# A change to a kernel

A Trainium2 kernel in raw Bass. Each change is traced through the code before it is run; then its result is given, and at the end why.

## The inputs

From the reference program:

~~~python
D_MODEL = 1024
BATCH = 1
SEQ = 512
DEPTH = 2
A_HEADS = 4
A_HEAD_DIM = 128
D_A = A_HEADS * A_HEAD_DIM
CHUNK = 128
B_GROUPS = 4
D_B = D_MODEL - D_A
B_CONV = 3
D_IN_AB = 2 * D_A + 3 * D_B
D_RNN = D_MODEL
LRU_HEADS = 8
LRU_HEAD_DIM = D_RNN // LRU_HEADS
C_CONV = 4
LRU_C = 8.0
N_GROUPS = 4
EXPERTS_PER_GROUP = 8
N_EXPERTS = N_GROUPS * EXPERTS_PER_GROUP
TOP_K = 2
D_EXPERT = 512
MOE_BLOCK = 128
N_EVEN = (DEPTH + 1) // 2
N_ODD = DEPTH // 2
EPS = 1e-6
CHUNK_2 = 64
Q_BLOCK = 128
NEG = -1e30
FOX_HEADS = 4
FOX_DIM = 64
DIFF_HEADS = 4
DIFF_QK = 64
DIFF_V = 2 * DIFF_QK
MLA_HEADS = 4
MLA_NOPE = 64
MLA_ROPE = 32
MLA_V = 64
MLA_Q_RANK = 256
MLA_KV_RANK = 128
ROPE_THETA = 10000.0
D_FF = 2816
CONV_W = 3
MIX_WIDTH = FOX_HEADS * FOX_DIM + DIFF_HEADS * DIFF_V + MLA_HEADS * MLA_V
IN_COLS = sum(IN_SIZES)
_drawn_inputs = setup_inputs
def setup_inputs(seed=0):
    out = dict(first_inputs(seed))
    for name, value in second_inputs(seed + 1).items():
        if name != "x":
            out[name + "_2"] = value
    return out
def setup_inputs(seed=0):
    import zlib
    import numpy as np
    out = dict(_drawn_inputs(seed))
    spreads = {}
    factors = {'c_b_a': 8.0,
     'c_b_x': 7.112,
     'moe_b_rg': 4.892,
     'diff_norm_g_2': 4.125,
     'q_norm_g_2': 8.0,
     'kv_norm_g_2': 8.0,
     'ln2_g_2': 3.183,
     'conv_b_2': 3.207}
    for name, (base, spread) in spreads.items():
        noise = np.random.default_rng([zlib.crc32(name.encode()), seed]).standard_normal(out[name].shape)
        drawn = base * np.exp(spread * noise) if base else spread * noise
        out[name] = __import__('jax').numpy.asarray(drawn.astype(out[name].dtype))
    for name, factor in factors.items():
        out[name] = (out[name] * factor).astype(out[name].dtype)
    return out
~~~

## The kernel

This version passes the check below. Parts that the changes do not touch are left out, as marked.

~~~python
import math
from contextlib import ExitStack
import numpy as np
import concourse.bass as bass
from concourse import mybir
F32 = mybir.dt.float32
F32R = mybir.dt.float32r
BF16 = mybir.dt.bfloat16
I32 = mybir.dt.int32
ALU = mybir.AluOpType
ACT = mybir.ActivationFunctionType
AX = mybir.AxisListType.X
P = 128
T = 512
NT = T // P
D = 1024
KD = D // P
NE = 32
CAP = 64
EPS = 1e-6
NEG = -1e30
UNIT = 2048
NRAW = 4
NSPLIT = 6
NOVER = T // CAP - 1
LAG = 3
# ... lines 27 to 50 left out
class Engine:
# ... lines 52 to 56 left out
    def now(self):
        return (self.sem, self.n)
    def did(self, ins):
        ins.then_inc(self.sem, 1)
        self.n += 1
        return (self.sem, self.n)
    def wait(self, *tokens):
        for sem, n in tokens:
            if n > self.seen.get(id(sem), 0):
                self.seen[id(sem)] = n
                self.e.wait_ge(sem, n)
class Banks:
    def __init__(self, nc):
        self.t = [nc.alloc_psum_tensor(f"ps{i}", [P, 512], F32) for i in range(8)]
        self.free = [()] * 8
        self.i = 7
    def take(self, pe):
        self.i = (self.i + 1) % 8
        pe.wait(*self.free[self.i])
# ... lines 76 to 78 left out
        self.key, self.parts, self.split, self.pool = key, parts, split, pool
        self.raw = self.width = self.arrived = None
        self.halves, self.slots, self.taken = [], [], ()
class Weights:
    def __init__(self, nc, SP, S, V, G):
        self.SP, self.S, self.V, self.G = SP, S, V, G
        self.raw = [nc.alloc_sbuf_tensor(f"raw{i}", [P, UNIT], F32) for i in range(NRAW)]
        self.hi = [nc.alloc_sbuf_tensor(f"whi{i}", [P, UNIT // 2], F32R) for i in range(NSPLIT)]
        self.lo = [nc.alloc_sbuf_tensor(f"wlo{i}", [P, UNIT // 2], F32R) for i in range(NSPLIT)]
# ... lines 88 to 93 left out
    def add(self, key, parts, split=True, pool=(False, True)):
        self.plan.append(Unit(key, parts, split, pool))
# ... lines 96 to 111 left out
        i, at = self.n_loaded % NRAW, 0
# ... lines 113 to 124 left out
        raw, hi, lo = self.raw[u.raw][:, h * w:h * w + w], self.hi[j][:, 0:w], self.lo[j][:, 0:w]
# ... lines 126 to 148 left out
def build(nc, A, pack, const, out, cap=CAP):
# ... lines 150 to 152 left out
def program(nc, A, pack, const, out):
    PE = Engine(nc, nc.tensor, "pe")
    V = Engine(nc, nc.vector, "dve")
    S = Engine(nc, nc.scalar, "act")
    G = Engine(nc, nc.gpsimd, "pool")
    SP = Engine(nc, nc.sync, "sp")
    banks = Banks(nc)
    W = Weights(nc, SP, S, V, G)
    dve, act, pool, pe = nc.vector, nc.scalar, nc.gpsimd, nc.tensor
    def sb(name, shape, dt=F32):
        return nc.alloc_sbuf_tensor(name, shape, dt)
    X = sb("X", [P, NT, D])
    CT = sb("CT", [P, NCONST])
    PK = sb("PK", [P, NPACK])
    SM = sb("SM", [P, 192])
    XR = sb("XR", [P, 4, 2])
    rbB = sb("rbB", [P, 2, 36])
    fgB = sb("fgB", [P, 2, 4])
    dnB = sb("dnB", [P, 2, 128])
# ... lines 172 to 177 stand in the diff
        count[0] += 1
        assert base + 4 * (off + int(np.prod(dims))) <= nc.sbuf_usable_end, (off, dims)
        return nc.alloc_sbuf_tensor_at(f"w{count[0]}_{off}", [P, *dims], dt, offset=base + 4 * off)
    def f32(ap):
        return ap.bitcast(F32)
    HTH = at(0, KD, T, dt=F32R)
    HTL = at(4096, KD, T, dt=F32R)
# ... lines 185 to 191 left out
    def join(*engines):
        for e in (PE, V, S, G):
# ... lines 194 to 200 stand in the diff
    for c in range(NT):
        nc.sync.dma_start(X[:, c, :], A["x"][0, P * c:P * c + P]).then_inc(s_x[c], 16)
# ... lines 203 to 205 left out
    smalls = [(fgB[:, :, :], A["fgate_b_2"].partition_broadcast(P)), (dnB[:, :, :], A["diff_norm_g_2"].partition_broadcast(P)),
              (rbB[:, :, 0:4], A["moe_b_rg"].partition_broadcast(P)),
              (rbB[:, :, 4:36], A["moe_b_re"].partition_broadcast(P))]
    for dst, src in smalls:
        nc.scalar.dma_start(dst, src).then_inc(s_in, 16)
# ... lines 211 to 213 left out
    def rstd(src, n, width, scratch_out, at, ready=()):
        for i in range(n):
            S.wait(*ready[i:i + 1])
            if ready:
                S.wait(*junk_free)
            t = S.did(act.activation(scratch_out(i), src(i), ACT.Square, accum_out=SM[:, at + i:at + i + 1]))
            if ready:
                junk_free[:] = [t]
        V.wait(t)
        t = V.did(dve.tensor_scalar(SM[:, at:at + n], SM[:, at:at + n], 1.0 / width, EPS, ALU.mult, ALU.add))
        S.wait(t)
        t = S.did(act.activation(SM[:, at:at + n], SM[:, at:at + n], ACT.Sqrt))
        V.wait(t)
        t = V.did(dve.reciprocal(SM[:, at:at + n], SM[:, at:at + n]))
        V.wait(t)
        return t
    def split_out(hi, lo, bank, gain, t):
        S.wait(t)
        t = S.did(act.activation(hi, bank, ACT.Copy if gain is None else ACT.Identity,
                                 scale=1.0 if gain is None else gain))
        V.wait(t)
        if gain is None:
            return V.did(dve.tensor_tensor(lo, bank, f32(hi), ALU.subtract))
        return V.did(dve.scalar_tensor_tensor(lo, bank, gain, f32(hi), ALU.mult, ALU.subtract))
    def to_features(src, nk, dst, gain, ready, rows=P, lo=None):
        PE.wait(*ready)
        done = []
        for k in range(nk):
            b, bank = banks.take(PE)
            for c in range(NT):
                i = pe.transpose(bank[0:rows, P * c:P * c + P], src(c, k), ident)
            t = PE.did(i)
            g = None if gain is None else gain(k)
            if lo is not None:
                t = split_out(dst(k), lo(k), bank[0:rows, :], g, t)
            elif k % 2:
                V.wait(t)
                if g is None:
                    t = V.did(dve.tensor_copy(dst(k), bank[0:rows, :]))
                else:
                    t = V.did(dve.tensor_scalar(dst(k), bank[0:rows, :], g, None, ALU.mult))
            else:
                S.wait(t)
                t = S.did(act.activation(dst(k), bank[0:rows, :], ACT.Copy if g is None else ACT.Identity,
                                         scale=1.0 if g is None else g))
            banks.free[b] = (t,)
            done.append(t)
        return done
    def hth(k):
        return HTH[:, k, :]
    def htl(k):
        return HTL[:, k, :]
    def norm_features(gain, xn):
# ... lines 267 to 275 stand in the diff
        k0 = 0
        for si, (ui, nk, h) in enumerate(steps):
            if h == 0:
                unit = W.take((key, ui))
            if between and h == 0:
                between(ui)
            PE.wait(*ready[k0:k0 + nk])
            hi, lo, there = unit.halves[h]
            PE.wait(*there)
            hi, lo = (w.rearrange("p (k n) -> p k n", k=nk) for w in (hi, lo))
            end = si == len(steps) - 1
            ts = []
            for o, (b, bank) in zip(outs, bs):
                for k in range(nk):
                    for pi, (wp, ap) in enumerate(((hi, a[0]), (hi, a[1]), (lo, a[0]))):
                        first = si == 0 and k == 0 and pi == 0
                        last = end and k == nk - 1 and pi == 2
                        if feature:
                            ins = pe.matmul(bank[:, :], wp[:, k, P * o:P * o + P], ap(k0 + k), start=first, stop=last)
                        else:
                            ins = pe.matmul(bank[:, 0:width], ap(k0 + k)[:, P * o:P * o + P], wp[:, k, :],
                                            start=first, stop=last)
                if end:
                    ts.append(PE.did(ins))
                    if o == outs[-1]:
                        W.done(unit, h, ts[-1])
            if end:
                for o, (b, bank), t in zip(outs, bs, ts):
                    banks.free[b] = (evac(o, bank, t),)
            else:
                W.done(unit, h, PE.did(ins))
            k0 += nk
    HALF = (4, 4)
    ALL4 = (0, 1, 2, 3)
    H = (hth, htl)
# ... lines 311 to 319 stand in the diff
            x = X[:, c, 512 * n:512 * n + 512]
            x_written[c] = V.did(dve.tensor_tensor(x, bank[:, :], x, ALU.add))
            return x_written[c]
# ... lines 323 to 332 stand in the diff
        V.wait(t)
        t = V.did(dve.tensor_tensor(z, z, src, ALU.min))
        S.wait(t)
        t = S.did(act.activation(z, z, ACT.Exp))
# ... lines 337 to 339 left out
        t = V.did(dve.reciprocal(s, s))
# ... lines 341 to 354 left out
        V.wait(t)
        t = V.did(dve.scalar_tensor_tensor(dst, q, -2.0, z, ALU.mult, ALU.add))
# ... lines 357 to 365 stand in the diff
        GB = at(12288, 4, 512)
        GC = at(14336, 4, 512)
        CV = at(16384, 4, 512)
        YA = at(18432, 4, 512)
        WS = at(20480, 4, 128)
        WT = at(20992, 4, 128)
        lnB = at(21504, 512)[:, :]
        XN = at(12288, 4, 1024)
        s_ws = nc.alloc_semaphore("s_ws")
# ... lines 375 to 405 stand in the diff
        def ev2(m, bank, t):
# ... lines 407 to 415 stand in the diff
            t = V.did(dve.tensor_scalar(y, g, col("b_conv_w", 8 + m), None, ALU.mult))
            for j in (1, 0):
                d = 2 - j
                V.wait(t)
                t = V.did(dve.scalar_tensor_tensor(y[:, d:T], g[:, 0:T - d], col("b_conv_w", 4 * j + m), y[:, d:T],
                                                   ALU.mult, ALU.add))
# ... lines 422 to 428 stand in the diff
            i = pe.transpose(bank[:, P * h:P * h + P], WS[:, h, :], ident)
# ... lines 430 to 436 stand in the diff
                                 start=True, stop=True))
            V.wait(t)
# ... lines 439 to 461 stand in the diff
        hready = norm_features(lambda k: col("norm_mix_g", 8 + k), at(12288, 4, 1024))
        lam = cols("c_lambda", 0, 8)
# ... lines 464 to 469 stand in the diff
            def ev(o, bank, t, s=s):
                m = 4 * s + o
                y, g = XC[:, m, :], XT[:, m % 4, :]
                S.wait(*r_xt[m % 4])
                tb = scopy(g, bank[:, :], t)
                V.wait(tb)
                t = V.did(dve.tensor_scalar(y, g, col("c_conv_w", 24 + m), col("c_conv_b", m), ALU.mult, ALU.add))
                for j in (2, 1, 0):
                    d = 3 - j
                    V.wait(t)
                    t = V.did(dve.scalar_tensor_tensor(y[:, d:T], g[:, 0:T - d], col("c_conv_w", 8 * j + m), y[:, d:T],
                                                       ALU.mult, ALU.add))
                r_xt[m % 4] = (t,)
# ... lines 483 to 545 stand in the diff
        def rows(w, u):
            return [(4, 512, w[512 * u:512 * u + 512].rearrange("(k p) n -> p k n", p=P))]
        for e in range(NE + 1):
            if e < NE:
                for u in range(2):
                    W.add(("g", layer, e, u), rows(wg[e], u), pool=POOL_G[u])
                for u in range(2):
                    W.add(("u", layer, e, u), rows(wu[e], u), pool=POOL_U[u])
# ... lines 554 to 557 left out
    def moe(layer):
        HB = [at(2048 * j, 4, 1024, dt=BF16) for j in range(3)]
        HF = at(8192, 4, 1024)
        HTF = at(12288, KD, T)
# ... lines 562 to 565 left out
        nc.scalar.dma_start(gB[:, :], A["norm_ffn_g"][layer].partition_broadcast(P)).then_inc(s_wr, 16)
        nc.scalar.dma_start(WR[:, :, 0:4], A["moe_w_rg"][layer].rearrange("(k p) n -> p k n", p=P)).then_inc(s_wr, 16)
        nc.scalar.dma_start(WR[:, :, 4:36], A["moe_w_re"][layer].rearrange("(k p) n -> p k n", p=P)).then_inc(s_wr, 16)
        rstd(lambda c: X[:, c, :], NT, D, lambda c: junk[:, :], 0, x_written)
        V.wait((s_wr, 48))
        ths = [V.did(dve.scalar_tensor_tensor(HF[:, c, :], X[:, c, :], SM[:, c:c + 1], gB[:, :], ALU.mult, ALU.mult))
               for c in range(NT)]
        hready = to_features(lambda c, k: HF[:, c, P * k:P * k + P], KD, lambda k: HTF[:, k, :], None, ths)
        for j in range(2):
            for c in range(NT):
                S.wait(ths[c])
                t = S.did(act.activation(HB[j][:, c, :], HF[:, c, :], ACT.Copy))
                V.wait(t, *hready)
                dst = HF if j == 0 else HB[2]
# ... lines 580 to 605 left out
        GC_ = [scs[:, 13, 2:3], scs[:, 14, 2:3]]
        EI = XR[:, 2 * layer, 0:1].bitcast(I32)
        NI = XR[:, 2 * layer + 1, 0:1].bitcast(I32)
        PE.wait((s_wr, 48), *hready)
        b, bank = banks.take(PE)
# ... lines 611 to 624 left out
        banks.free[b] = (t,)
# ... lines 626 to 636 left out
        V.wait(S.did(act.activation(GE, GE, ACT.Exp)))
# ... lines 638 to 650 left out
        V.wait(S.did(act.activation(ed, ed, ACT.Exp)))
# ... lines 652 to 664 left out
        PE.wait(V.now())
        b, bank = banks.take(PE)
# ... lines 667 to 677 left out
        banks.free[b] = (t,)
# ... lines 679 to 685 left out
        ST = [at(17408, 512, dt=F32R), at(17920, 512, dt=F32R)]
        XG = [at(8192, 2, 8, P, dt=F32R), at(10240, 2, 8, P, dt=F32R)]
        YH = [at(12288, 1024, dt=F32R), at(14336, 1024, dt=F32R)]
        YL = [at(13312, 1024, dt=F32R), at(15360, 1024, dt=F32R)]
# ... lines 690 to 694 left out
        YT = [at(22528, 512), at(23040, 512)]
        YF = at(23552, 1024)
        PE.wait(*h_split, V.now())
        S.wait(PE.now(), V.now())
        G.wait(V.now())
        V.wait(V.now(), S.now(), PE.now())
# ... lines 701 to 711 left out
        def gather(p, j, ready):
            u = p % 2
            PE.wait(ready)
# ... lines 715 to 735 left out
        def slots(p, ready):
            u = p % 2
            PE.wait(ready)
# ... lines 739 to 749 left out
            V.wait(ts, *r_gp[u])
# ... lines 751 to 772 left out
        def evacuate(dst, b, bank, t, free):
            S.wait(t, *free)
# ... lines 775 to 798 left out
        def contract(e, ready, between):
            u, h = e % 2, e % 2
            PE.wait(ready)
# ... lines 802 to 817 left out
            for n in range(2):
# ... lines 819 to 821 left out
                V.wait(ta, *r_yf[0])
# ... lines 823 to 827 left out
        def weigh(p, ready, tgate):
            u = p % 2
            S.wait(tgate, *ready, *r_y[u])
            ta = S.did(act.activation(YH[u][:, :], YF[:, :], ACT.Identity, scale=GC_[u]))
            V.wait(ta)
# ... lines 833 to 836 left out
        def combine(t, ready, c):
            PE.wait(*ready)
# ... lines 839 to 859 left out
        PE.wait(V.now())
# ... lines 861 to 871 left out
        picked, tw, gu, ys, sl, xs = {}, {}, {}, {}, {}, {}
# ... lines 873 to 919 left out
        with nc.If(nblocks > 0):
            s_w, s_l = s_loop_w, s_loop
            nc.sync.wait_ge(*PE.now())
            with nc.Fori(0, nblocks):
                n = [0]
                def step(eng, ins):
                    ins.then_inc(s_l, 1)
# ... lines 927 to 1018 left out
    s_loop_w = nc.alloc_semaphore("s_loop_w")
# ... lines 1020 to 1028 stand in the diff
        O = at(8192, 4, 1024)
        XN = at(8192, 4, 1024)
        PBT = at(12288, LAG + 1, 512)
        PB = [PBT[:, j, :] for j in range(LAG + 1)]
# ... lines 1033 to 1062 stand in the diff
        V.wait(S.now())
# ... lines 1064 to 1069 stand in the diff
        raw, _, there = unit.halves[0]
        wq = raw[:, 0:768].rearrange("p (k n) -> p k n", k=2)
# ... lines 1072 to 1074 left out
        for c in range(NT):
            b, bank = banks.take(PE)
            for k in range(2):
                ins = pe.matmul(bank[:, 0:384], CTT[:, k, P * c:P * c + P], wq[:, k, :], start=(k == 0), stop=(k == 1))
# ... lines 1079 to 1091 stand in the diff
                V.did(dve.tensor_tensor(x1, x1, cos[:, c, :], ALU.mult))
                t = V.did(dve.tensor_tensor(x2, x2, cos[:, c, :], ALU.mult))
                V.wait(t)
                V.did(dve.tensor_tensor(x1, x1, a, ALU.subtract))
# ... lines 1096 to 1117 stand in the diff
        turns = [0]
        def scores(m, job):
            qc, q, k, vals, dv, scale, bias, finish = job
            n = P * (qc + 1)
            mx, sm = AT[:, m % 8:m % 8 + 1], AT[:, 8 + m % 8:9 + m % 8]
            if callable(bias):
                bias = bias()
# ... lines 1125 to 1135 left out
        def turn(m, job, t):
# ... lines 1137 to 1141 left out
            for j in range(qc + 1):
                ins = pe.transpose(bank[:, P * j:P * j + P], PB[u][:, P * j:P * j + P], ident)
# ... lines 1144 to 1152 left out
        def values(m, job, tc, tr_):
            qc, q, k, vals, dv, scale, bias, finish = job
# ... lines 1155 to 1157 left out
            for j in range(qc + 1):
                ins = pe.matmul(bank[:, 0:dv], PTB[w_][:, P * j:P * j + P], vals(j), start=(j == 0), stop=(j == qc))
            t = PE.did(ins)
            r_pt[w_] = (t,)
            V.wait(tr_, t)
            banks.free[b] = (finish(bank, AT[:, 8 + m % 8:9 + m % 8]),)
        def to_o(dst):
# ... lines 1165 to 1176 stand in the diff
                    values(*second[m - LAG - 1])
            turns[0] += nj
        mask = cst("mask")
        PE.wait(S.now(), V.now())
        V.wait(PE.now())
        S.wait(PE.now())
        jobs = []
# ... lines 1184 to 1199 stand in the diff
                u = (NT * h + qc) % 4
                def alibi(h=h, fresh=(qc == BLOCKS[0])):
                    w_ = h % 2
                    if fresh:
                        V.wait(V.now())
                        t = V.did(dve.scalar_tensor_tensor(BT[:, w_, :], cst("dist"), -slopes[h], mask, ALU.mult, ALU.add))
                        V.wait(t)
                bias = BT[:, h % 2, 512 - P * (qc + 1):512]
                vals = lambda j, h=h: DV[:, j, P * h:P * h + P]
                o = O[:, qc, 256 + P * h:384 + P * h]
                def f1(bank, sm, u=u):
                    return V.did(dve.tensor_scalar(O1B[:, u, :], bank[:, 0:128], sm, None, ALU.mult))
                def f2(bank, sm, u=u, o=o):
                    V.wait(nlam)
                    t = V.did(dve.tensor_tensor(sm, sm, LS[:, 3:4], ALU.mult))
                    V.wait(t)
                    return V.did(dve.scalar_tensor_tensor(o, bank[:, 0:128], sm, O1B[:, u, :], ALU.mult, ALU.add))
# ... lines 1217 to 1227 stand in the diff
        t = V.did(dve.tensor_tensor(LF, FV[:, :, 256:260], fgB[:, i, :].unsqueeze(1).to_broadcast([P, 4, 4]), ALU.add))
# ... lines 1229 to 1236 stand in the diff
                ins = pe.matmul(bank[:, 4 * c:4 * c + 4], cst("trii") if j == c else cst("ones"), LF[:, j, :],
                                start=(j == 0), stop=(j == c))
# ... lines 1239 to 1244 stand in the diff
            ins = pe.transpose(bank[0:4, P * c:P * c + P], CU[:, c, :], ident)
        V.wait(PE.did(ins))
        t = V.did(dve.tensor_copy(CROW[0:4, :], bank[0:4, :]))
        banks.free[b] = (t,)
        crow = t
        jobs = []
        PE.wait(S.now(), V.now())
        for h in range(4):
            for qc in BLOCKS:
                def fox_bias(h=h, qc=qc):
                    if qc == BLOCKS[0]:
# ... lines 1256 to 1259 left out
                        S.wait(t, S.now())
# ... lines 1261 to 1266 left out
                    tb = S.did(act.activation(BT[:, u, 0:n], NB[:, 0:n], ACT.Identity, bias=CU[:, qc, h:h + 1]))
                    G.wait(tb)
                    tb = G.did(pool.affine_select(out=BT[:, u, n - P:n], in_=BT[:, u, n - P:n], compare_op=ALU.is_ge,
                                                  fill=NEG, base=0, pattern=[[-1, 128]], channel_multiplier=1))
                    V.wait(tb)
                    r_bt[u] = ((V.sem, V.n + 1),)
                    return BT[:, u, 0:n]
                r = 64 * (h % 2)
                jobs.append((qc, FQK[r:r + 64, h // 2, P * qc:P * qc + P], FQK[r:r + 64, 2 + h // 2, :],
# ... lines 1276 to 1306 stand in the diff
        w, wd = A["w_up_2"][i], A["w_down_2"][i]
        for m0, groups in FFN_PARTS:
            m = m0
            for n in groups:
                plan_cols(("fg", i, m), w, P * m, P * n)
                plan_cols(("fu", i, m), w, 2816 + P * m, P * n)
# ... lines 1313 to 1319 left out
    def ffn(i):
# ... lines 1321 to 1324 left out
        XN = at(8192, 4, 1024)
        hready = norm_features(lambda k: col("ln2_g_2", 8 * i + k), XN)
        r_g = [()] * 4
        r_a = ()
        def conv(y, bank, f, t, free):
            S.wait(t, *free)
            t = S.did(act.activation(y, bank[:, :], ACT.Identity, bias=col("conv_b_2", 44 * i + f),
                                     scale=col("conv_w_2", 132 * i + 88 + f)))
# ... lines 1333 to 1338 left out
        for m0, groups in FFN_PARTS:
            m = m0
            aready = []
            for n in groups:
# ... lines 1343 to 1347 left out
                def ev_u(o, bank, t, m=m, m0=m0, r_a=r_a, aready=aready):
                    y = UU[:, o, :]
                    t = tb = conv(y, bank, 22 + m + o, t, r_g[o])
                    V.wait(t, *r_g[o])
                    t = V.did(dve.tensor_tensor(y, y, GG[:, o, :], ALU.mult))
                    S.wait(*r_a)
                    t = split_out(AH[:, m + o - m0, :], AL[:, m + o - m0, :], y, None, t)
                    r_g[o] = (t,)
                    aready.append(t)
                    return tb
# ... lines 1358 to 1366 left out
    def final_norm(g, dst):
# ... lines 1368 to 1370 left out
        nc.scalar.dma_start(gB, A[g].partition_broadcast(P)).then_inc(s_g, 16)
# ... lines 1372 to 1458 left out
~~~

## The check

Each version is built for the chip and then run in the instruction-level simulator with its race detector on. The run must end, and the outputs must be finite and agree with the reference within bounds. A version can fail by a data race, a semaphore race, a deadlock, NaN or inf, wrong values, a read of memory that it has not written, or a refusal by the build. The simulator fills memory that was never written with NaN and refuses most reads of bytes that still belong to an earlier tile.

## Change 1, to the kernel above

~~~diff
--- before.py
+++ after.py
@@ -172,6 +172,7 @@
     AT = sb("AT", [P, 16])
     sb_cum = sb("sb_cum", [P, 80])
     LS = sb("LS", [P, 4])
+    junk = sb("junk", [P, D], BF16)
     base = (nc.sbuf_base + 63) // 64 * 64
     count = [0]
     def at(off, *dims, dt=F32):
@@ -194,7 +195,6 @@
             e.wait(*(o.now() for o in (PE, V, S, G)))
     ident = cst("ident")
     junk_free = []
-    junk = sb("junk", [P, D], BF16)
     s_in = nc.alloc_semaphore("s_in")
     s_x = [nc.alloc_semaphore(f"s_x{c}") for c in range(NT)]
     s_c = nc.alloc_semaphore("s_c")
@@ -267,9 +267,9 @@
         rstd(lambda c: X[:, c, :], NT, D, lambda c: junk[:, :], 0, x_written)
         ts = [V.did(dve.tensor_scalar(xn[:, c, :], X[:, c, :], SM[:, c:c + 1], None, ALU.mult)) for c in range(NT)]
         return to_features(lambda c, k: xn[:, c, P * k:P * k + P], KD, hth, gain, ts, lo=htl)
-    def plan_cols(key, w, c0, n):
-        for u in range(2):
-            W.add((key, u), [(4, n, w[512 * u:512 * u + 512, c0:c0 + n].rearrange("(k p) n -> p k n", p=P))])
+    def plan_cols(key, w, c0, n, order=(0, 1)):
+        for j, u in enumerate(order):
+            W.add((key, j), [(4, n, w[512 * u:512 * u + 512, c0:c0 + n].rearrange("(k p) n -> p k n", p=P))])
     def dense(key, ks, outs, width, a, evac, ready, feature=False, between=None):
         bs = [banks.take(PE) for _ in outs]
         steps = [(ui, nk // 2, h) for ui, nk in enumerate(ks) for h in range(2)]
@@ -311,9 +311,9 @@
     def scopy(dst, src, t, func=ACT.Copy, **kw):
         S.wait(t)
         return S.did(act.activation(dst, src, func, **kw))
-    def plan_out(key, w):
+    def plan_out(key, w, order=(0, 1)):
         for n in range(2):
-            plan_cols((key, n), w, 512 * n, 512)
+            plan_cols((key, n), w, 512 * n, 512, order)
     def add_to_x(n):
         def evac(c, bank, t):
             V.wait(t)
@@ -323,10 +323,10 @@
         return evac
     def hush():
         quiet[:] = [V.now(), S.now(), PE.now()]
-    def project_out(key, a, ready):
+    def project_out(key, a, ready, between=None):
         hush()
         for n in range(2):
-            dense((key, n), HALF, ALL4, 512, a, add_to_x(n), ready)
+            dense((key, n), HALF, ALL4, 512, a, add_to_x(n), ready, between=None if n else between)
     def log_sigmoid(dst, src, z, s, q, ready):
         V.wait(*ready)
         t = V.did(dve.tensor_scalar(z, src, -1.0, None, ALU.mult))
@@ -357,9 +357,9 @@
         V.wait(t)
         return t
     def plan_ab():
-        for s in range(5):
+        for s in (2, 3, 4, 1, 0):
             plan_cols(("ab", s), A["ab_w_in"][0], 512 * s, 512)
-        plan_out("abo", A["ab_w_out"][0])
+        plan_out("abo", A["ab_w_out"][0], order=(1, 0))
     def mixer_ab():
         U = at(8192, 4, 512)
         VV = at(10240, 4, 512)
@@ -375,31 +375,6 @@
         nc.scalar.dma_start(WS[:, :, :], A["a_ws"][0].rearrange("h t s -> t h s")).then_inc(s_ws, 16)
         nc.scalar.dma_start(lnB, A["a_ln_g"][0].partition_broadcast(P)).then_inc(s_ws, 16)
         hready = norm_features(lambda k: col("norm_mix_g", k), XN)
-        dense(("ab", 0), HALF, ALL4, 512, H,
-              lambda c, bank, t: scopy(U[:, c, :], bank[:, :], t, ACT.Gelu_apprx_tanh), hready)
-        tv = []
-        def ev(c, bank, t):
-            S.wait(t)
-            t = S.did(act.activation(VV[:, c, :], bank[:, :], ACT.Gelu_apprx_tanh, accum_out=SM[:, 8 + c:9 + c]))
-            tv.append(t)
-            return t
-        dense(("ab", 1), HALF, ALL4, 512, H, ev, hready)
-        V.wait(tv[-1])
-        t = V.did(dve.tensor_scalar(SM[:, 8:12], SM[:, 8:12], 1.0 / 512, None, ALU.mult))
-        V.wait(t)
-        tc = []
-        for c in range(NT):
-            tc.append(V.did(dve.tensor_scalar(VV[:, c, :], VV[:, c, :], SM[:, 8 + c:9 + c], None, ALU.subtract)))
-        S.wait(tc[-1])
-        rstd(lambda c: VV[:, c, :], NT, 512, lambda c: CV[:, c, :], 12)
-        V.wait((s_ws, 32))
-        for c in range(NT):
-            vdone = V.did(dve.scalar_tensor_tensor(VV[:, c, :], VV[:, c, :], SM[:, 12 + c:13 + c], lnB,
-                                                   ALU.mult, ALU.mult))
-        G.wait((s_ws, 32))
-        for h in range(4):
-            tw = G.did(pool.affine_select(out=WS[:, h, :], in_=WS[:, h, :], compare_op=ALU.is_ge, fill=0.0, base=0,
-                                          pattern=[[-1, 128]], channel_multiplier=1))
         dense(("ab", 2), HALF, ALL4, 512, H, lambda m, bank, t: scopy(GB[:, m, :], bank[:, :], t), hready, True)
         dense(("ab", 3), HALF, ALL4, 512, H, lambda m, bank, t: scopy(GC[:, m, :], bank[:, :], t), hready, True)
         tg = S.now()
@@ -407,9 +382,9 @@
             V.wait(t, tg)
             return V.did(dve.tensor_tensor(GC[:, m, :], bank[:, :], GC[:, m, :], ALU.mult))
         dense(("ab", 4), HALF, ALL4, 512, H, ev2, hready, True)
-        projected = PE.now()
-        V.wait(V.now(), S.now())
-        S.wait(projected)
+        V.wait(V.now())
+        YCH = at(12288, 4, 512, dt=F32R)
+        YCL = at(14336, 4, 512, dt=F32R)
         yconv = []
         for m in range(4):
             g, y = GC[:, m, :], CV[:, m, :]
@@ -422,7 +397,11 @@
             V.wait(t)
             t = V.did(dve.tensor_tensor(y, y, GB[:, m, :], ALU.mult))
             V.wait(t)
-            yconv.append(split_out(HTH[:, 4 + m, :], HTL[:, 4 + m, :], y, None, t))
+            yconv.append(split_out(YCH[:, m, :], YCL[:, m, :], y, None, t))
+        G.wait((s_ws, 32))
+        for h in range(4):
+            tw = G.did(pool.affine_select(out=WS[:, h, :], in_=WS[:, h, :], compare_op=ALU.is_ge, fill=0.0, base=0,
+                                          pattern=[[-1, 128]], channel_multiplier=1))
         PE.wait(tw)
         b, bank = banks.take(PE)
         for h in range(4):
@@ -430,7 +409,31 @@
         t = PE.did(i)
         tw = scopy(WT[:, :, :], bank[:, :].rearrange("p (a b) -> p a b", a=4), t)
         banks.free[b] = (tw,)
+        tv = []
+        def ev(c, bank, t):
+            S.wait(t)
+            t = S.did(act.activation(VV[:, c, :], bank[:, :], ACT.Gelu_apprx_tanh, accum_out=SM[:, 8 + c:9 + c]))
+            tv.append(t)
+            return t
+        dense(("ab", 1), HALF, ALL4, 512, H, ev, hready)
+        V.wait(tv[-1])
+        t = V.did(dve.tensor_scalar(SM[:, 8:12], SM[:, 8:12], 1.0 / 512, None, ALU.mult))
+        V.wait(t)
+        tc = []
+        for c in range(NT):
+            tc.append(V.did(dve.tensor_scalar(VV[:, c, :], VV[:, c, :], SM[:, 8 + c:9 + c], None, ALU.subtract)))
+        rstd(lambda c: VV[:, c, :], NT, 512, lambda c: junk[:, 0:512], 12, tc)
+        V.wait((s_ws, 32))
+        for c in range(NT):
+            vdone = V.did(dve.scalar_tensor_tensor(VV[:, c, :], VV[:, c, :], SM[:, 12 + c:13 + c], lnB,
+                                                   ALU.mult, ALU.mult))
+        uready = []
+        def ev_u(c, bank, t):
+            uready.append(scopy(U[:, c, :], bank[:, :], t, ACT.Gelu_apprx_tanh))
+            return uready[-1]
+        dense(("ab", 0), HALF, ALL4, 512, H, ev_u, hready)
         PE.wait(tw, vdone)
+        V.wait(*uready)
         for h in range(4):
             b, bank = banks.take(PE)
             t = PE.did(pe.matmul(bank[:, :].rearrange("p (a b) -> p a b", a=4), WT[:, h, :], VV[:, :, P * h:P * h + P],
@@ -439,23 +442,25 @@
             ty = V.did(dve.scalar_tensor_tensor(YA[:, :, P * h:P * h + P], bank[:, :].rearrange("p (a b) -> p a b", a=4),
                                                 col("a_ws_b", h), U[:, :, P * h:P * h + P], ALU.add, ALU.mult))
             banks.free[b] = (ty,)
-        yt = to_features(lambda c, k: YA[:, c, P * k:P * k + P], 4, hth, None, [ty], lo=htl)
-        project_out("abo", H, yt + yconv)
+        def transposes(ui):
+            if ui == 1:
+                yconv.extend(to_features(lambda c, k: YA[:, c, P * k:P * k + P], 4, hth, None, [ty], lo=htl))
+        project_out("abo", (lambda k: YCH[:, k, :] if k < 4 else hth(k - 4), lambda k: YCL[:, k, :] if k < 4 else htl(k - 4)),
+                    yconv, transposes)
     def plan_lru():
         w = A["c_w_in"][0]
-        for s in range(2):
-            plan_cols(("xr", s), w, 1024 + 512 * s, 512)
+        for key, c0 in ((("xr", 0), 1024), (("xr", 1), 1536), (("gt", 0), 0)):
+            plan_cols(key, w, c0, 512)
         W.add("gates", [(8, 128, A["c_w_a"][0].rearrange("h i j -> i h j")),
                         (8, 128, A["c_w_x"][0].rearrange("h i j -> i h j"))], split=False)
-        for s in range(2):
-            plan_cols(("gt", s), w, 512 * s, 512)
+        plan_cols(("gt", 1), w, 512, 512)
         plan_out("lruo", A["c_w_out"][0])
     def mixer_rglru():
         XC = at(8192, 8, 512)
         RB = at(12288, 8, 512)
         IB = at(16384, 8, 512)
         XT = at(20480, 4, 512)
-        TT = at(22528, 4, 512)
+        GT = [at(22528, 4, 512), XT]
         AA = at(8192, 8, 512)
         YH = at(8192, 8, 512, dt=F32R)
         YL = at(16384, 8, 512, dt=F32R)
@@ -464,6 +469,7 @@
         log_sigmoid(SM[:, 32:40], lam, SM[:, 40:48], SM[:, 48:56], SM[:, 56:64], [])
         t = V.did(dve.tensor_scalar(SM[:, 32:40], SM[:, 32:40], 8.0, None, ALU.mult))
         V.wait(t)
+        lam_ready = V.did(dve.tensor_scalar(SM[:, 80:88], SM[:, 32:40], -1.0, None, ALU.mult))
         r_xt = [()] * 4
         xc_ready = []
         for s in range(2):
@@ -483,63 +489,66 @@
                 xc_ready.append(t)
                 return tb
             dense(("xr", s), HALF, ALL4, 512, H, ev, hready, True)
+        def gelu_part(s):
+            def ev(o, bank, t):
+                S.wait(*(r_xt[o] if s else ()))
+                return scopy(GT[s][:, o, :], bank[:, :], t, ACT.Gelu_apprx_tanh)
+            dense(("gt", s), HALF, ALL4, 512, H, ev, hready, True)
+            return S.now()
+        gelus = [gelu_part(0)]
         unit = W.take("gates")
         raw, _, there = unit.halves[0]
         PE.wait(*there, *xc_ready)
         S.wait(*hready)
         wg_ = raw[:, :].rearrange("p (g h j) -> p g h j", g=2, h=8)
-        for g, dst, bias in ((0, RB, "c_b_a"), (1, IB, "c_b_x")):
-            for h in range(8):
+        gated = []
+        for h in range(8):
+            for g, dst, bias in ((0, RB, "c_b_a"), (1, IB, "c_b_x")):
                 b, bank = banks.take(PE)
                 t = PE.did(pe.matmul(bank[:, :], wg_[:, g, h, :], XC[:, h, :], start=True, stop=True))
                 banks.free[b] = (scopy(dst[:, h, :], bank[:, :], t, ACT.Sigmoid, bias=col(bias, h)),)
+            gated.append(S.now())
         W.done(unit, 0, t)
-        S.wait(t)
-        V.wait(S.now())
-        ta = []
+        ti = []
         for h in range(8):
-            V.did(dve.tensor_tensor(IB[:, h, :], IB[:, h, :], XC[:, h, :], ALU.mult))
-            ta.append(V.did(dve.tensor_scalar(RB[:, h, :], RB[:, h, :], SM[:, 32 + h:33 + h], None, ALU.mult)))
+            G.wait(gated[h], xc_ready[h])
+            ti.append(G.did(pool.tensor_tensor(IB[:, h, :], IB[:, h, :], XC[:, h, :], ALU.mult)))
         tb = []
+        S.wait(lam_ready)
         for h in range(8):
-            S.wait(ta[h])
-            t = S.did(act.activation(AA[:, h, :], RB[:, h, :], ACT.Exp))
+            S.wait(ti[h], gated[h])
+            S.did(act.activation(AA[:, h, :], RB[:, h, :], ACT.Exp, scale=SM[:, 32 + h:33 + h]))
+            t = S.now()
             S.wait(t)
-            tb.append(S.did(act.activation(RB[:, h, :], RB[:, h, :], ACT.Tanh, scale=-1.0)))
-        r_tt = [()] * 4
+            tb.append(S.did(act.activation(RB[:, h, :], RB[:, h, :], ACT.Tanh, scale=SM[:, 80 + h:81 + h])))
+        q = junk[:, :].bitcast(F32)
         scanned = []
         ts = []
+        V.wait(*junk_free)
         for h in range(8):
-            q = TT[:, h % 4, :]
-            if h >= 4:
-                V.wait(ts[h - 4])
-            V.wait(tb[h])
+            V.wait(tb[h], V.now())
             t = V.did(dve.tensor_tensor(q, AA[:, h, :], AA[:, h, :], ALU.mult))
             V.wait(t)
             t = V.did(dve.scalar_tensor_tensor(RB[:, h, :], q, 1.0, RB[:, h, :], ALU.add, ALU.mult))
             S.wait(t)
             ts.append(S.did(act.activation(RB[:, h, :], RB[:, h, :], ACT.Sqrt)))
+        junk_free[:] = [t]
+        yready = []
+        def outputs(s):
+            for o in range(4):
+                m, y = 4 * s + o, GT[s][:, o, :]
+                V.wait(gelus[s], scanned[m])
+                t = V.did(dve.tensor_tensor(y, y, RB[:, m, :], ALU.mult))
+                V.wait(t)
+                yready.append(split_out(YH[:, m, :], YL[:, m, :], y, None, t))
         for h in range(8):
-            V.wait(ts[h])
+            V.wait(ts[h], ti[h])
             t = V.did(dve.tensor_tensor(IB[:, h, :], IB[:, h, :], RB[:, h, :], ALU.mult))
             V.wait(t)
             scanned.append(V.did(dve.tensor_tensor_scan(RB[:, h, :], AA[:, h, :], IB[:, h, :], 0.0, ALU.mult, ALU.add)))
-        r_tt = [scanned[-1]] * 4
-        yready = []
-        for s in range(2):
-            def ev2(o, bank, t, s=s):
-                m = 4 * s + o
-                q = TT[:, o, :]
-                S.wait(r_tt[o])
-                tb = scopy(q, bank[:, :], t, ACT.Gelu_apprx_tanh)
-                V.wait(tb, scanned[m])
-                t = V.did(dve.tensor_tensor(q, q, RB[:, m, :], ALU.mult))
-                V.wait(t)
-                t = split_out(YH[:, m, :], YL[:, m, :], q, None, t)
-                r_tt[o] = t
-                yready.append(t)
-                return tb
-            dense(("gt", s), HALF, ALL4, 512, H, ev2, hready, True)
+        gelus.append(gelu_part(1))
+        outputs(0)
+        outputs(1)
         project_out("lruo", (lambda k: YH[:, k, :], lambda k: YL[:, k, :]), yready)
     def plan_moe(layer):
         wg, wu, wd = A["moe_w_gate"][layer], A["moe_w_up"][layer], A["moe_w_down"][layer]
@@ -1020,9 +1029,10 @@
     def plan_att(i):
         w = A["w_in_2"][i]
         plan_cols(("mla", i), w, 2308, 416)
+        plan_cols(("dq", i), w, 772, 512)
         W.add(("up", i), [(2, 384, A["w_uq_2"][i].rearrange("(k p) n -> p k n", p=P)),
                           (1, 512, A["w_ukv_2"][i].rearrange("(k p) n -> p k n", p=P))], split=False)
-        for key, c0, n in (("dq", 772, 512), ("dk", 1284, 512), ("dv", 1796, 512), ("fv", 512, 260), ("fqk", 0, 512)):
+        for key, c0, n in (("dk", 1284, 512), ("dv", 1796, 512), ("fv", 512, 260), ("fqk", 0, 512)):
             plan_cols((key, i), w, c0, n)
         plan_out(("atto", i), A["w_o_2"][i])
     def attention(i):
@@ -1033,30 +1043,47 @@
         PTT = at(14336, 2, 512)
         PTB = [PTT[:, j, :] for j in range(2)]
         BT = at(15360, 2, 512)
-        CM = at(16384, 4, 416)
-        KV = at(18048, 4, 512)
-        QT = at(20096, 4, 512)
-        KT = at(22144, 4, 512)
-        DQ = at(16384, 4, 512)
-        DK = at(18432, 4, 512)
-        DV = at(20480, 4, 512)
-        O1B = at(22528, 4, 128)
-        FQK = at(16384, 4, 512)
-        FV = at(18432, 4, 260)
-        NB = at(19472, 512)[:, :]
-        CROW = at(19984, 512)
+        VM = O[:, :, 0:256]
+        Q1 = O[:, :, 256:640]
+        K1 = O[:, :, 640:1024].rearrange("p c (h n) -> p c h n", h=4)
+        CTT = at(12288, 3, 512)
+        KR = at(14336, 4, 32)
+        QT = at(16384, 4, 512)
+        KT = at(18432, 4, 512)
+        DQ = at(20480, 4, 512)
+        CM = at(22528, 4, 384)
+        DK = at(22528, 4, 512)
+        DV = at(16384, 4, 512)
+        O1B = at(18432, 4, 128)
+        SQ = at(18944, 16, 128, dt=BF16)
+        FQK = at(20480, 4, 512)
+        FV = at(22528, 4, 260)
+        NB = at(23568, 512)[:, :]
+        CROW = at(24080, 512)
         LQ = at(24192, 4, 64)
         LM = at(24448, 2, 64)
+        tr = at(24576, 2, 16)
         s_lq = nc.alloc_semaphore(f"s_lq{i}")
         S.wait(*quiet)
         for j, nm in enumerate(("lam_q1_2", "lam_k1_2", "lam_q2_2", "lam_k2_2")):
             nc.scalar.dma_start(LQ[:, j, :], A[nm][i].partition_broadcast(P)).then_inc(s_lq, 16)
         hready = norm_features(lambda k: col("ln1_g_2", 8 * i + k), XN)
-        dense(("mla", i), HALF, ALL4, 416, H, lambda c, bank, t: scopy(CM[:, c, :], bank[:, 0:416], t), hready)
-        Q1 = at(8192, 4, 384)
-        K1 = at(9728, 4, 4, 96)
-        tr = at(11264, 4, 64)
-        CTT = at(12288, 3, 512)
+        def cm_evac(c, bank, t):
+            scopy(CM[:, c, :], bank[:, 0:384], t)
+            return scopy(KR[:, c, :], bank[:, 384:416], t)
+        dense(("mla", i), HALF, ALL4, 416, H, cm_evac, hready)
+        V.wait((s_lq, 64))
+        t1 = V.did(dve.tensor_tensor(LM[:, 0, :], LQ[:, 0, :], LQ[:, 1, :], ALU.mult))
+        t1 = V.did(dve.tensor_tensor(LM[:, 1, :], LQ[:, 2, :], LQ[:, 3, :], ALU.mult))
+        V.wait(t1)
+        t1 = V.did(dve.tensor_reduce(LS[:, 0:2], LM[:, :, :], AX, ALU.add))
+        S.wait(t1)
+        t1 = S.did(act.activation(LS[:, 0:2], LS[:, 0:2], ACT.Exp))
+        V.wait(t1)
+        t1 = V.did(dve.tensor_tensor(LS[:, 2:3], LS[:, 1:2], LS[:, 0:1], ALU.subtract))
+        V.wait(t1)
+        lam_init = 0.8 - 0.6 * math.exp(-0.3 * i)
+        nlam = V.did(dve.tensor_scalar(LS[:, 3:4], LS[:, 2:3], -lam_init, None, ALU.add))
         S.wait(S.now())
         rstd(lambda c: CM[:, c, 0:256], NT, 256, lambda c: Q1[:, c, 0:256], 16)
         rstd(lambda c: CM[:, c, 256:384], NT, 128, lambda c: Q1[:, c, 256:384], 20)
@@ -1064,6 +1091,7 @@
         for c in range(NT):
             V.did(dve.tensor_scalar(CM[:, c, 0:256], CM[:, c, 0:256], SM[:, 16 + c:17 + c], None, ALU.mult))
             t = V.did(dve.tensor_scalar(CM[:, c, 256:384], CM[:, c, 256:384], SM[:, 20 + c:21 + c], None, ALU.mult))
+        dense(("dq", i), HALF, ALL4, 512, H, lambda m, bank, t: scopy(DQ[:, m, :], bank[:, :], t), hready, True)
         cready = to_features(lambda c, k: CM[:, c, P * k:P * k + P], 3, lambda k: CTT[:, k, :],
                              lambda k: col("q_norm_g_2", 2 * i + k) if k < 2 else col("kv_norm_g_2", i), [t])
         unit = W.take(("up", i))
@@ -1079,13 +1107,16 @@
             banks.free[b] = (scopy(Q1[:, c, :], bank[:, 0:384], PE.did(ins)),)
             b, bank = banks.take(PE)
             ins = pe.matmul(bank[:, :], CTT[:, 2, P * c:P * c + P], wkv[:, 0, :], start=True, stop=True)
-            banks.free[b] = (scopy(KV[:, c, :], bank[:, :], PE.did(ins)),)
+            t = PE.did(ins)
+            kv = bank[:, :].rearrange("p (h n) -> p h n", h=4)
+            scopy(VM[:, c, :].rearrange("p (h n) -> p h n", h=4), kv[:, :, 64:128], t)
+            banks.free[b] = (scopy(K1[:, c, :, 0:64], kv[:, :, 0:64], t),)
         W.done(unit, 0, PE.now())
         V.wait(S.now())
         for c in range(NT):
             for x1, x2 in [(Q1[:, c, 96 * h + 64:96 * h + 80], Q1[:, c, 96 * h + 80:96 * h + 96]) for h in range(4)] + \
-                    [(CM[:, c, 384:400], CM[:, c, 400:416])]:
-                a, b_ = tr[:, 0, 0:16], tr[:, 1, 0:16]
+                    [(KR[:, c, 0:16], KR[:, c, 16:32])]:
+                a, b_ = tr[:, 0, :], tr[:, 1, :]
                 V.did(dve.tensor_tensor(a, x2, sin[:, c, :], ALU.mult))
                 t = V.did(dve.tensor_tensor(b_, x1, sin[:, c, :], ALU.mult))
                 V.wait(t)
@@ -1096,22 +1127,11 @@
                 t = V.did(dve.tensor_tensor(x2, x2, b_, ALU.add))
                 V.wait(t)
         for h in range(4):
-            t = V.did(dve.tensor_copy(K1[:, :, h, 0:64], KV[:, :, P * h:P * h + 64]))
-            t = V.did(dve.tensor_copy(K1[:, :, h, 64:96], CM[:, :, 384:416]))
+            t = V.did(dve.tensor_copy(K1[:, :, h, 64:96], KR[:, :, :]))
+        S.wait(nlam)
+        dense(("dk", i), HALF, ALL4, 512, H, lambda m, bank, t: scopy(DK[:, m, :], bank[:, :], t), hready, True)
         to_features(lambda c, h: Q1[:, c, 96 * h:96 * h + 96], 4, lambda h: QT[0:96, h, :], None, [t], rows=96)
         to_features(lambda c, h: K1[:, c, h, :], 4, lambda h: KT[0:96, h, :], None, [t], rows=96)
-        V.wait((s_lq, 64))
-        t1 = V.did(dve.tensor_tensor(LM[:, 0, :], LQ[:, 0, :], LQ[:, 1, :], ALU.mult))
-        t1 = V.did(dve.tensor_tensor(LM[:, 1, :], LQ[:, 2, :], LQ[:, 3, :], ALU.mult))
-        V.wait(t1)
-        t1 = V.did(dve.tensor_reduce(LS[:, 0:2], LM[:, :, :], AX, ALU.add))
-        S.wait(t1)
-        t1 = S.did(act.activation(LS[:, 0:2], LS[:, 0:2], ACT.Exp))
-        V.wait(t1)
-        t1 = V.did(dve.tensor_tensor(LS[:, 2:3], LS[:, 1:2], LS[:, 0:1], ALU.subtract))
-        V.wait(t1)
-        lam_init = 0.8 - 0.6 * math.exp(-0.3 * i)
-        nlam = V.did(dve.tensor_scalar(LS[:, 3:4], LS[:, 2:3], -lam_init, None, ALU.add))
         r_p = [()] * (LAG + 1)
         r_pt = [(), ()]
         r_bt = [(), ()]
@@ -1165,12 +1185,14 @@
             def finish(bank, sm):
                 return V.did(dve.tensor_scalar(dst, bank[:, 0:64], sm, None, ALU.mult))
             return finish
-        def run(jobs):
+        def run(jobs, meanwhile=None):
             nj, m0 = len(jobs), turns[0]
             first, second = [], []
             for m in range(nj + LAG + 1):
                 if m < nj:
                     first.append(scores(m0 + m, jobs[m]))
+                if m == LAG - 1 and meanwhile:
+                    meanwhile()
                 if LAG <= m < nj + LAG:
                     second.append(turn(*first[m - LAG]))
                 if m > LAG:
@@ -1184,16 +1206,12 @@
         for h in range(4):
             for qc in BLOCKS:
                 jobs.append((qc, QT[0:96, h, P * qc:P * qc + P], KT[0:96, h, :],
-                             lambda j, h=h: KV[:, j, P * h + 64:P * h + 128], 64, 96 ** -0.5,
+                             lambda j, h=h: VM[:, j, 64 * h:64 * h + 64], 64, 96 ** -0.5,
                              mask[:, 512 - P * (qc + 1):512], to_o(O[:, qc, 768 + 64 * h:832 + 64 * h])))
         run(jobs)
         S.wait(PE.now())
         V.wait(PE.now())
-        for key, dst in (("dq", DQ), ("dk", DK)):
-            dense((key, i), HALF, ALL4, 512, H, lambda m, bank, t, dst=dst: scopy(dst[:, m, :], bank[:, :], t), hready, True)
-        dense(("dv", i), HALF, ALL4, 512, H, lambda c, bank, t: scopy(DV[:, c, :], bank[:, :], t), hready)
         jobs = []
-        PE.wait(S.now(), V.now())
         slopes = [2.0 ** (-2.0 * (h + 1)) for h in range(4)]
         for h in range(4):
             for qc in BLOCKS:
@@ -1217,11 +1235,32 @@
                 b1 = (lambda bias=bias, alibi=alibi: (alibi(), bias)[1])
                 jobs.append((qc, DQ[0:64, h, P * qc:P * qc + P], DK[0:64, h, :], vals, 128, 0.125, b1, f1))
                 jobs.append((qc, DQ[64:128, h, P * qc:P * qc + P], DK[64:128, h, :], vals, 128, 0.125, bias, f2))
-        run(jobs)
-        S.wait(PE.now())
-        V.wait(PE.now())
+        def values_of_diff():
+            dense(("dv", i), HALF, ALL4, 512, H, lambda c, bank, t: scopy(DV[:, c, :], bank[:, :], t), hready)
+            PE.wait(S.now())
+        run(jobs, values_of_diff)
+        S.wait(V.now())
+        for c in range(NT):
+            for h in range(4):
+                t = S.did(act.activation(SQ[:, 4 * c + h, :], O[:, c, 256 + P * h:384 + P * h], ACT.Square,
+                                         accum_out=SM[:, 64 + 4 * c + h:65 + 4 * c + h]))
+        a = SM[:, 64:80]
+        V.wait(t)
+        t = V.did(dve.tensor_scalar(a, a, 1.0 / 128, EPS, ALU.mult, ALU.add))
+        S.wait(t)
+        t = S.did(act.activation(a, a, ACT.Sqrt))
+        V.wait(t)
+        t = V.did(dve.reciprocal(a, a))
+        V.wait(t)
+        for c in range(NT):
+            for h in range(4):
+                o = O[:, c, 256 + P * h:384 + P * h]
+                t = V.did(dve.scalar_tensor_tensor(o, o, SM[:, 64 + 4 * c + h:65 + 4 * c + h], dnB[:, i, :],
+                                                   ALU.mult, ALU.mult))
+        V.wait(t)
+        for c in range(NT):
+            diff_done = V.did(dve.tensor_scalar(O[:, c, 256:768], O[:, c, 256:768], 1.0 - lam_init, None, ALU.mult))
         dense(("fv", i), HALF, ALL4, 260, H, lambda c, bank, t: scopy(FV[:, c, :], bank[:, 0:260], t), hready)
-        dense(("fqk", i), HALF, ALL4, 512, H, lambda m, bank, t: scopy(FQK[:, m, :], bank[:, :], t), hready, True)
         LF = sb_cum[:, 0:16].rearrange("p (c h) -> p c h", c=4)
         CU = sb_cum[:, 16:32].rearrange("p (c h) -> p c h", c=4)
         V.wait(S.now())
@@ -1229,8 +1268,9 @@
         V.wait(t)
         z = [sb_cum[:, 32 + 16 * j:48 + 16 * j] for j in range(3)]
         t = log_sigmoid(sb_cum[:, 16:32], sb_cum[:, 0:16], z[0], z[1], z[2], [t])
-        t = V.did(dve.tensor_copy(sb_cum[:, 0:16], sb_cum[:, 16:32]))
-        PE.wait(t)
+        tlf = V.did(dve.tensor_copy(sb_cum[:, 0:16], sb_cum[:, 16:32]))
+        dense(("fqk", i), HALF, ALL4, 512, H, lambda m, bank, t: scopy(FQK[:, m, :], bank[:, :], t), hready, True)
+        PE.wait(tlf)
         b, bank = banks.take(PE)
         for c in range(NT):
             for j in range(c + 1):
@@ -1239,6 +1279,13 @@
         V.wait(PE.did(ins))
         t = V.did(dve.tensor_copy(sb_cum[:, 16:32], bank[:, 0:16]))
         banks.free[b] = (t,)
+        oready = [()] * KD
+        def features_of_o(ks):
+            for k, t in zip(ks, to_features(lambda c, j: O[:, c, P * ks[j]:P * ks[j] + P], len(ks),
+                                            lambda j: HTH[:, ks[j], :], None, [diff_done, V.now()],
+                                            lo=lambda j: HTL[:, ks[j], :])):
+                oready[k] = t
+        features_of_o((6, 7, 2, 3))
         PE.wait(t)
         b, bank = banks.take(PE)
         for c in range(NT):
@@ -1276,31 +1323,8 @@
                              lambda j, h=h: FV[:, j, 64 * h:64 * h + 64], 64, 0.125, fox_bias,
                              to_o(O[:, qc, 64 * h:64 * h + 64])))
         r_bt[0] = r_bt[1] = (V.now(),)
-        run(jobs)
-        V.wait(V.now())
-        S.wait(V.now())
-        sq = at(12288, 16, 128)
-        for c in range(NT):
-            for h in range(4):
-                t = S.did(act.activation(sq[:, 4 * c + h, :], O[:, c, 256 + P * h:384 + P * h], ACT.Square,
-                                         accum_out=SM[:, 64 + 4 * c + h:65 + 4 * c + h]))
-        a = SM[:, 64:80]
-        V.wait(t)
-        t = V.did(dve.tensor_scalar(a, a, 1.0 / 128, EPS, ALU.mult, ALU.add))
-        S.wait(t)
-        t = S.did(act.activation(a, a, ACT.Sqrt))
-        V.wait(t)
-        t = V.did(dve.reciprocal(a, a))
-        V.wait(t)
-        for c in range(NT):
-            for h in range(4):
-                o = O[:, c, 256 + P * h:384 + P * h]
-                t = V.did(dve.scalar_tensor_tensor(o, o, SM[:, 64 + 4 * c + h:65 + 4 * c + h], dnB[:, i, :],
-                                                   ALU.mult, ALU.mult))
-        V.wait(t)
-        for c in range(NT):
-            t = V.did(dve.tensor_scalar(O[:, c, 256:768], O[:, c, 256:768], 1.0 - lam_init, None, ALU.mult))
-        oready = to_features(lambda c, k: O[:, c, P * k:P * k + P], KD, hth, None, [t], lo=htl)
+        run(jobs, lambda: features_of_o((4, 5)))
+        features_of_o((0, 1))
         project_out(("atto", i), H, oready)
     FFN_PARTS = ((0, (4, 4, 4)), (12, (4, 4, 2)))
     def plan_ffn(i):
~~~

### Trace

1. Hunks in order.
 - `junk` moves ahead of `base`, so every `at()` offset shifts by up to 2048 bytes.
 - `plan_cols`/`plan_out` gain `order`; `project_out` gains `between`.
 - mixer_ab: projections run 2, 3, 4, 1, 0; conv output goes to `YCH`/`YCL` (12288, 14336); the Square scratch is `junk`; YA transposes run inside the output projection.
 - mixer_rglru: `gt` 0 comes before the gates, `GT=[22528, XT]`; the IB product is on Pool; scales are folded into Exp/Tanh; `q` is junk viewed as F32; SM[80:88] is new.
 - attention: new map (`VM`, `Q1`, `K1` inside O; KR, QT, KT, DQ, CM, DK, DV, O1B, SQ, FQK, FV, NB, CROW, tr); lambda, diff norm and transposes move earlier; `run` gains `meanwhile`.

2. Space. Highest `at` word: before, 24576 (`LM`, `YF`); after, `tr` 24576+32 = 24608, with CROW 24080+512 = 24592. Bytes: raw 32768, hi+lo 49152, X 16384, small tiles 768+32+288+32+1024+64+320+16 = 2544, junk 2048, `at` region 98432; sum 201328. The Trainium skill gives about 208 KiB usable, leaving about 11,500 bytes for CT and PK. Visible constants (ident, mask, dist, trii, ones, cos, sin) come to about 1536 words, 6144 bytes; visible columns to about 486 words, 1944 bytes. That leaves about 3.5 KB for unseen constants. NCONST and NPACK are left out, so this stays a residual risk, not a finding.

3. Weight order. ab is planned 2,3,4,1,0 and taken 2,3,4,1,0. lru: xr0, xr1, gt0, gates, gt1, both ways. Attention: mla, dq, up, dk, dv, fv, fqk, both ways. With `order=(1, 0)`, unit j=0 holds rows 512..1023 and meets `ap(0..3)` = YCH; j=1 holds rows 0..511 and meets `hth(k - 4)`. Products match.

4. ab convolution. `V.wait(V.now())` drops S. Is GB visible to V? `ev2` already did `V.wait(t, tg)`, with tg taken after the S copies of GB and GC. Trip m=0: V reads GC[0], GB[0] into CV[0], then `split_out` has S wait that V token and write YCH[0] over GB[0]; V writes YCL[0] over GC[0] after its own reads. m=3 is identical with its own slices. XN under them was read by PE before the projections. Closed.

5. ab gate. `rstd(..., junk[:, 0:512], 12, tc)` waits tc[c] per row and junk_free; shapes are 512 to 512. VV is scaled after rstd's V.wait; PE waits `tw, vdone`; V waits `*uready` before reading U. WS: Pool waits s_ws 32, PE waits the Pool token. All present.

6. Interleaved transposes. Dense n=0 holds four banks; `between(1)` takes the other four of eight, so no open accumulation bank is taken. `yconv` is the very list passed as `ready`, extended to 8 before `PE.wait(*ready[4:6])`. S writes HTH after a PE transpose that follows the ("ab",0) matmuls; the Trainium skill says matmuls complete in program order, so the old readers are done. `hush()` precedes these transposes: could a moe DMA overwrite YA? The S queue issues that DMA after S's own waits on the last YA transpose. Its target offsets are left out (WR, gB), but they coexist with HTF (12288..16383) over YCH/YCL. The printed lines show no conflict.

7. rglru gates. h=0: S writes RB[0], IB[0]; `gated[0]=S.now()` follows both. Pool waits gated and xc_ready, both operands SBUF fp32, legal there. Exp writes AA[h] over XC[h] after `S.wait(ti[h], gated[h])`: Pool's read has ended, and both PE reads ended before gated. `lam_ready` covers SM[80:88] and the earlier SM[32:40]. exp(c·r) and tanh(-c·r) equal the old values. Tanh in place follows a wait on Exp.

8. `q` is one buffer now: is it overwritten while read? `V.wait(tb[h], V.now())` waits the previous h's second op; the second op waits the first. 1024 bf16 is 512 F32 words. `junk_free[:] = [t]` leaves the last V reader for the next rstd, which has `ready` and so waits it. Entry waits the old S token.

9. rglru outputs. V waits `ts[h], ti[h]`, multiplies IB, scans. `gelu_part(1)` writes XT rows after r_xt[o], the last convolution read (m=4..7). In `outputs`, V waits gelus[s] and scanned[m]; YH[m] lands on AA[m] and YL[m] on IB[m], both already read by that scan. GT0 and GT1 are each used in their own s. Closed.

10. Attention front. KR (14336..14463) and CM are written by S; the second copy's token frees the bank, covering the first in the strict-FIFO ScalarE queue. Lambda reads LQ after s_lq 64. Q1 scratch overlies XN, whose PE readers finished before mla. K1 and VM read `kv` halves 0:64 and 64:128 of each 128, as the old KV indices did. `V.wait(S.now())` precedes rope; K1's last 32 columns come from KR.

11. DK (22528..24575) overlaps CM, LQ and LM. CM's last PE read precedes CTT k=2's S copy; LQ/LM reads precede nlam, and `S.wait(nlam)` stands before the dense. tr starts at 24576, just outside. Closed.

12. MLA run. PTT lies on KR: V's last KR read is the token `t` that the K1 transposes waited on, and S and V then wait PE.now(). Finishes write O columns 768..1023 over K1, already transposed; VM (0..255) remains until fox. DQ and DK (20480..24575) are untouched by PBT, PTT, BT, QT, KT.

13. Diff run. Is DV ready when first read? `meanwhile` fires at m=2; values start at m=4, after `PE.wait(S.now())`. DV overlays QT, released by `S.wait(PE.now())` after the MLA run. O1B overlays KT, guarded by V's wait. `PE.wait(S.now(), V.now())` before jobs is gone, but the same wait before MLA covers DQ and DK. `turn` receives no bank, so `scores` must free its own; those lines are left out.

14. Diff norm. `S.wait(V.now())` covers the last f2. SQ occupies words 18944..19967 over dead KT. The in-place multiply waits the reciprocal, the final scale waits the multiply. FV, NB, CROW end at 23568, 24080, 24592 without mutual overlap; FQK overlays DQ. Their writers follow later PE work than the old readers.

15. Early features. (6,7,2,3) follows the fqk dense, so overwriting HTH/HTL is safe; O there is MLA output plus diff columns behind `[diff_done, V.now()]`. The function's `t` is local, so the outer `PE.wait(t)` still means the CU copy. (4,5) at fox m=2 reads O 512..767, disjoint from fox writes. `r_bt` uses V.n+1, but `meanwhile` runs between scores calls, so the next V op is still that score's. (0,1) waits the run's V tokens; all eight oready slots are filled.

16. Deadlock: each added wait names an already emitted token, so no new cycle arises. The riskiest new access is DK over LQ, LM and CM, closed by `S.wait(nlam)` and the CTT copies. No fault is established; the unseen constant widths leave a small space risk. The forecast is a pass.

Verdict before the run: it passes the check (chance of passing: 80 in 100).

### Result

The version passed the check.

## Why change 1 passed

A near version failed with a data race:

~~~text
RaceCondition: Single-core race (core 0)
WRITE(junk) without proper synchronization with prior op READ(w1_0_49) which is PE instruction #423, but this WRITE is only synchronized with PE instructions through #420.
Prior Instruction I-878 :  PE Matmult out=[dt.float32@ps1_set:[[512, 128], [1, 512]]] in=[dt.float32r@wlo4_set:[[1024, 128], [1, 512]], dt.float32r@w1_0_49_set:[[4096, 128], [1, 128]]] start_tensor_calc=False stop_tensor_calc=False tile_size=(128, 128) tile_position=(0, 0) 
[cut]
~~~

From that version to this one:

~~~diff
--- before.py
+++ after.py
@@ -173,4 +173,5 @@
     sb_cum = sb("sb_cum", [P, 80])
     LS = sb("LS", [P, 4])
+    junk = sb("junk", [P, D], BF16)
     base = (nc.sbuf_base + 63) // 64 * 64
     count = [0]
@@ -195,5 +196,4 @@
     ident = cst("ident")
     junk_free = []
-    junk = sb("junk", [P, D], BF16)
     s_in = nc.alloc_semaphore("s_in")
     s_x = [nc.alloc_semaphore(f"s_x{c}") for c in range(NT)]
~~~

The place that could most easily have broken is the position of `junk`. `base = (nc.sbuf_base + 63) // 64 * 64` is read once, and `at()` places every working tile from that address. In the near version `junk = sb("junk", [P, D], BF16)` comes after `base`, beside `junk_free = []`. Its 2048 bytes then lie over the start of the `at()` region, which is `HTH = at(0, KD, T, dt=F32R)`.

The message shows this: a WRITE to `junk` meets an earlier PE READ of `w1_0_49`, the name that `at()` gives its first tile at offset 0, so `HTH`. Its row step of 4096 elements is KD·T = 8·512. The write was ordered with PE only through #420, while the read is #423.

Moving the allocation above `base` raises `nc.sbuf_base` first, so the two no longer share bytes. The new uses of `junk` need this: `rstd(..., lambda c: junk[:, 0:512], 12, tc)` runs right after `dense(("ab", 1), ...)`, while `HTH` is still needed by `dense(("ab", 0), ...)`. That this call is the pair reported is likely; the message names no source line.

The deciding rule, that the late allocation shares bytes with `at(0, ...)`, comes from the code together with the message.

On a chip. No chip run of this version is shown, and a pass in the simulator leaves that open.

The trace in hindsight. Steps 1 and 2 saw the move, but only as an offset shift and a space cost. No step found that a `junk` allocated after `base` lies on `HTH`, so the trace's riskiest access (DK over LQ, LM and CM) was not the one that the near version broke.

No step of the trace is shown to be false. Step 2's sum stands, and so does its margin of about 11,500 bytes: `junk` now has 2048 bytes of its own, where before it overlapped the `at` region.

Steps 2, 6 and 13 rested partly on left-out lines: NCONST and NPACK, the moe offsets, and the bank release in `scores`. The pass settles the build's space doubt and, for the simulator only, the other two.

To carry over. When a kernel takes a base address from the allocator and places tiles by hand above it, check that every ordinary allocation stands before the base is read, above all when a change gives such a buffer new uses while the first hand-placed tile is live.
